# Two-layer trunk with mLSTM, banded attention, memory attention and gated channel mixing

A Trainium2 kernel in Tile, and a series of changes to it. Each change is traced through the code, then its result is given.

The kernel splits the fp32 operands of its large products into a high and a low `F32R` part and forms most such products from three matmuls that accumulate in PSUM. Most weights are loaded into `wr` tiles by the sync queue, split on Activation and Vector, and kept in three numbered blocks `wh0`/`wl0` to `wh2`/`wl2`, which `weight_tiles` takes in turn unless a call names one; the `sizes` entry of `wh2`, in a line left out, gives it one slot. Each `ChannelMixer` computes its first two hidden tiles by plain products, then runs the remaining ones through `step`, which uses block sums (`Forms`) while the previous tile finishes in `Tail`. The down products in `step` go to PSUM tiles of tag `tr`, are copied out by Activation, and are summed in DRAM by accumulating DMAs. Semaphores and slots follow from the recorded accesses, and inside `tc.manual_schedule` the PE, Activation and Vector queues keep the order of the code.

## The inputs

The reference program's inputs, by name, type and shape:

~~~text
x: float32 [1, 512, 1024]
mem: float32 [1, 256, 1024]
norm_mix_g: float32 [2, 1024]
norm_ffn_g: float32 [2, 1024]
a_w_in: float32 [1, 1024, 3336]
a_gate_b: float32 [1, 8]
a_conv_w: float32 [1, 4, 1536]
a_conv_b: float32 [1, 1536]
a_head_g: float32 [1, 768]
a_w_out: float32 [1, 1024, 1024]
kv_norm_g: float32 [1024]
w_kv: float32 [1024, 1536]
b_w_in: float32 [1, 1024, 1024]
b_rel_bias: float32 [1, 12, 192]
b_w_out: float32 [1, 1024, 1024]
mem_w_kv: float32 [2, 1024, 512]
ffn_w_up: float32 [2, 1024, 5632]
ffn_conv_w: float32 [2, 3, 2816]
ffn_conv_b: float32 [2, 2816]
ffn_w_down: float32 [2, 2816, 1024]
final_g: float32 [1024]
~~~

## The kernel

This version passes the check below. Parts that the changes do not touch are left out, as marked.

~~~python
from contextlib import ExitStack
from itertools import islice
import concourse.bass as bass
import concourse.tile as tile
from concourse import mybir
from concourse._compat import with_exitstack
from concourse.masks import make_identity
F32 = mybir.dt.float32
F32R = mybir.dt.float32r
I32 = mybir.dt.int32
AF = mybir.ActivationFunctionType
ALU = mybir.AluOpType
AX = mybir.AxisListType
P = 128
D = 1024
S = 512
KT = D // P
TT = S // P
MEM = 256
AW = 768
AH = 4
DH = AW // AH
BH = 12
HD = 64
DFF = 2816
RW = 640
FT = DFF // P
EPS = 1e-6
NEG = -1e30
BIG = 3e38
VECS = (
    (("gmix", 16), ("gffn", 16), ("gkv", 8), ("cw", 48), ("cb", 12), ("hg", 6)),
    (("fw0", 66), ("fb0", 22)),
    (("fw1", 66), ("fb1", 22)),
)
PLAIN, LAST, LATE = 2, 6, 8
LOADS = [(0, 2, 0, 4), (0, 2, 4, 6), (0, 2, 6, 8)]
LOADS += [(2, 4, 2 * i, 2 * i + 2) for i in range(4)]
LOADS += [(4 * g, 4 * g + 4, 2 * i, 2 * i + 2) for g in (1, 2, 3) for i in range(4)]
EARLY, BEHIND_NORM = ({4: 1, 5: 1}, {5: 1, 7: 1}), (2, 2)
LATE_ROW = {11: 2, 12: 3, 13: 4, 14: 5, 15: 0, 16: 1, 17: 6, 18: 7}
UNITS = {PLAIN + i: tuple((i, j) for j in range(*LOADS[i][2:])) for i in range(len(LOADS))}
H = S // 2
def f(ap):
    return ap.bitcast(F32)
@with_exitstack
def trunk(
    ctx: ExitStack,
    tc: tile.TileContext,
    x,
    mem,
    vecs,
    a_w_in,
    a_gate_b,
    a_w_out,
# ... lines 56 to 64 left out
):
    nc = tc.nc
    V, A, G = nc.vector, nc.scalar, nc.gpsimd
    cpool = ctx.enter_context(tc.tile_pool(name="cpool", bufs=1))
    pool = ctx.enter_context(tc.tile_pool(name="pool", bufs=1))
    psum = ctx.enter_context(tc.tile_pool(name="psum", bufs=1, space=bass.MemoryType.PSUM))
    HALF = 16
# ... lines 72 to 74 left out
    bufs = {tag: n for tag, (n, _) in sizes.items()}
    pbufs = {"mm": 3, "sc": 3, "tr": 2}
    count = [0]
    dram = ctx.enter_context(tc.tile_pool(name="dram", bufs=1, space=bass.MemoryType.DRAM))
    def sb(tag, shape, dtype=F32):
        count[0] += 1
        return pool.tile(shape, dtype, tag=tag, name=f"{tag}{count[0]}", bufs=bufs[tag])
    def ps(tag):
        count[0] += 1
        return psum.tile([P, S], F32, tag=tag, name=f"p{tag}{count[0]}", bufs=pbufs[tag])
    for tag, (n, size) in sizes.items():
        pool.tile([P, size], F32, tag=tag, name=f"first_{tag}", bufs=n)
    smalls = [0]
    def small(n=4, dtype=F32):
        smalls[0] += 1
        i = smalls[0] % 26
        return sb("s0" if i < 6 else "s1" if i < 12 else "s2", [P, 16], dtype)[:, :n]
    ident = cpool.tile([P, P], F32, name="ident")
    make_identity(nc, ident)
    ones = cpool.tile([P, P], F32, name="ones")
    V.memset(ones, 1.0)
    onesr = cpool.tile([P, P], F32R, name="onesr")
    V.tensor_copy(onesr, ones)
    maskf = cpool.tile([P, P], F32, name="maskf")
# ... lines 99 to 103 left out
    eps = cpool.tile([P, 1], F32, name="eps")
    V.memset(eps, EPS)
    mcf = cpool.tile([P, 3, 2], F32, name="mcf")
    V.memset(mcf, 0.0)
    V.memset(mcf[:, 0, 0:1], 1.0)
    V.memset(mcf[:HD, 1, 0:1], 1.0)
    V.memset(mcf[HD:, 1, 1:2], 1.0 / HD)
    V.memset(mcf[:HD, 2, 1:2], 1.0 / HD)
    V.memset(mcf[HD:, 2, 0:1], 1.0)
    HEADS = (slice(0, HD), slice(HD, P))
    pin = tc.keep_in_program_order
    def split(hi, lo, src, on_act=True, pinned=False):
        high = A.copy(hi, src) if on_act else V.tensor_copy(hi, src)
        low = V.tensor_tensor(out=lo, in0=src, in1=f(hi), op=ALU.subtract)
        if pinned:
            pin(high)
            pin(low)
        return high, low
    def load(src, a, b, extra=None):
        n = b + (extra.shape[-1] if extra is not None else 0)
        raw = sb("wr", [P, D])[:, : a * n].rearrange("p (a b) -> p a b", a=a)
        if isinstance(src, list):
            for i, one in enumerate(src):
                nc.sync.dma_start(raw[:, i, :], one)
        else:
            nc.sync.dma_start(raw[:, :, :b], src)
        if extra is not None:
            nc.sync.dma_start(raw[:, :, b:], extra)
        return raw
    turn = [0]
    def weight_tiles(a, b, block=None):
        i = turn[0] % 3 if block is None else block
        turn[0] = i + 1
        tiles = []
        for tag in ("wh", "wl"):
            t = sb(f"{tag}{i}", [P, D + HALF * (i < 2)], F32R)
            at = HALF if i < 2 and (block is None) == (tag == "wh") else 0
            tiles.append(t[:, at : at + a * b].rearrange("p (a b) -> p a b", a=a))
        return tiles
    def parts(raw, pinned=False, block=None):
        _, a, b = raw.shape
        hi, lo = weight_tiles(a, b, block)
        split(hi, lo, raw, pinned=pinned)
        return hi, lo
    def halves(raw):
        _, a, b = raw.shape
        return weight_tiles(a, b)
    def weights(*args):
        return parts(load(*args))
    def rows(w, c0, n, k0=0, k1=None):
        k1 = k1 if k1 is not None else w.shape[0] // P
        return w[k0 * P : k1 * P, c0 : c0 + n].rearrange("(k p) c -> p k c", p=P)
    def mm3(o, lh, ll, rh, rl, first, last, more=False):
        nc.tensor.matmul(o, lh, rh, start=first, stop=False, skip_group_check=more)
        nc.tensor.matmul(o, lh, rl, start=False, stop=False, skip_group_check=more)
        nc.tensor.matmul(o, ll, rh, start=False, stop=last, skip_group_check=more)
    def project(w, c0, act, tag="mm", parts=None):
        n = len(act)
        wh, wl = parts or weights(rows(w, c0, P), n, P)
        o = ps(tag)
        for k in range(n):
            mm3(o, wh[:, k, :], wl[:, k, :], act[k][0], act[k][1], k == 0, k == n - 1)
            yield
        return o
    def run(gen):
        while True:
            try:
                next(gen)
            except StopIteration as end:
                return end.value
    def chain(*gens):
        for g in gens:
            yield from g
    def pair_of(a, b):
        first = yield from a
        second = yield from b
        return first, second
    def weave(job, filler, each, lead=0):
        due = lead
        for n in chain([0], job):
            due += each if n is None else each * n
            while due >= 1:
                due -= 1
                next(filler, None)
    def until(there, filler):
        while not there():
            next(filler)
    def rsqrt(y, v):
        n = v.shape[-1]
# ... lines 193 to 200 left out
    def diagonal(c):
        cs = [small(TT, F32R) for _ in range(2)]
        split(*cs, c, on_act=False)
        dgs = []
        for c in cs:
# ... lines 206 to 211 left out
            )
            dgs.append(dg)
        return dgs
    def spread(dgs, tag):
        o = ps(tag)
        for i, dg in enumerate(dgs):
            nc.tensor.matmul(o, onesr, dg, start=i == 0, stop=i == 1)
        return o
    def logarithms():
        pin(A.preload_act_table_set("natural_log_exp_and_others"))
    class Norm:
        def __init__(self):
            self.acc = self.row = None
        def add(self, t):
            if self.acc is None:
                self.acc = sb("rb", [P, S])
                A.activation(self.acc, t, AF.Square)
            else:
                sq = sb("t", [P, S])
                A.activation(sq, t, AF.Square)
                V.tensor_add(self.acc, self.acc, sq)
        def finish(self):
            parts = [sb("t", [P, S], F32R) for _ in range(2)]
            self.split = split(*parts, self.acc)
            yield 7.4
            o = ps("sc")
            for i, part in enumerate(parts):
                nc.tensor.matmul(o, onesr, part, start=i == 0, stop=i == 1)
            v, r, t = sb("rb", [P, S]), sb("t", [P, S]), sb("t", [P, S])
            A.activation(t, o, AF.Ln, scale=1.0 / D, bias=eps)
            V.tensor_scalar(v, o, 1.0 / D, EPS, op0=ALU.mult, op1=ALU.add)
            A.activation(r, t, AF.Exp, scale=-0.5)
            A.activation(t, r, AF.Square)
            yield 4
            V.scalar_tensor_tensor(t, t, -0.5, v, op0=ALU.mult, op1=ALU.mult)
            self.row = sb("rb", [P, S])
            V.scalar_tensor_tensor(self.row, t, 1.5, r, op0=ALU.add, op1=ALU.mult)
        def scale(self, o):
            v, r, t, self.col = small(), small(), small(), small()
            V.tensor_scalar(v, o, 1.0 / D, EPS, op0=ALU.mult, op1=ALU.add)
            A.activation(t, o, AF.Ln, scale=1.0 / D, bias=eps)
            A.activation(r, t, AF.Exp, scale=-0.5)
            V.tensor_mul(t, r, r)
            V.scalar_tensor_tensor(t, t, -0.5, v, op0=ALU.mult, op1=ALU.mult)
            V.scalar_tensor_tensor(self.col, t, 1.5, r, op0=ALU.add, op1=ALU.mult)
        def diagonals(self):
            self.dg = diagonal(self.col)
        def spread(self):
            b = spread(self.dg, "sc")
            self.row = sb("rb", [P, S])
            V.tensor_copy(self.row, b)
    def scaled(t, g):
        hi, lo = sb("u", [P, S], F32R), sb("u", [P, S], F32R)
        A.activation(hi, t, AF.Copy, scale=g)
        V.scalar_tensor_tensor(lo, t, g, f(hi), op0=ALU.mult, op1=ALU.subtract)
        return hi, lo
    col = {}
    raw_vectors = {}
    def load_vectors(i, stage=None, copy=V.tensor_copy):
        n = sum(k for _, k in VECS[i])
        at = sum(k for group in VECS[:i] for _, k in group)
        if stage != 1:
            raw_vectors[i] = sb("t", [P, P])
            nc.sync.dma_start(raw_vectors[i][:n, :], vecs[at : at + n, :])
        if stage != 0:
            tp = ps("tr")
            nc.tensor.transpose(tp[:, :n], raw_vectors[i][:n, :], ident[:n, :n])
            cols = cpool.tile([P, n], F32, name=f"cols{i}")
# ... lines 280 to 284 left out
    gateb = cpool.tile([P, 2 * AH], F32, name="gateb")
    spill = [dram.tile([P, D], F32, name=f"memkv{l}") for l in range(2)]
    memr = [sb("u", [P, S]).rearrange("p (m c) -> p m c", m=2) for _ in range(KT // 2)]
    kvraw = [sb("u", [P, S]) for _ in range(KT)]
    for k in range(KT):
        if k % 2 == 0:
            src = mem[:, k * P : (k + 2) * P].rearrange("(m p) c -> p m c", p=P)
            nc.sync.dma_start(memr[k // 2], src)
        nc.sync.dma_start(kvraw[k], mem_w_kv[0][k * P : (k + 1) * P, :])
    xw = [sb("pt", [P, 5 * S]) for _ in range(2)]
    xr = [xw[T // 2][:, (T % 2) * D : (T % 2 + 1) * D] for T in range(TT)]
    kraw1 = [load(rows(mem_w_kv[1], 0, MEM, 4 * u, 4 * u + 4), 4, MEM) for u in range(2)]
    load_vectors(0, 0)
    for T in range(TT):
        nc.sync.dma_start(xr[T], x[T * P : (T + 1) * P, :])
    nc.sync.dma_start(gateb, bass.AP(tensor=a_gate_b.tensor, offset=a_gate_b.offset, ap=[[0, P], [1, 2 * AH]]))
    vraw1 = [load(rows(mem_w_kv[1], MEM, MEM, 4 * u, 4 * u + 4), 4, MEM) for u in range(2)]
    def key_products(os_, wh, wl, k0):
        for k in range(wh.shape[1]):
            for i, o in enumerate(os_):
                c = slice(i * P, (i + 1) * P)
                mm3(o, wh[:, k, c], wl[:, k, c], *memT[k0 + k], k0 + k == 0, k0 + k == KT - 1)
    def value_products(os_, wh, wl, k0):
        for k in range(wh.shape[1]):
            for m, o in enumerate(os_):
                lh, ll = (t[:, m * P : (m + 1) * P] for t in memT[k0 + k])
                mm3(o, lh, ll, wh[:, k, :], wl[:, k, :], k0 + k == 0, k0 + k == KT - 1)
    def value_products_by_parts(os_, wh, wl, k0):
        n = wh.shape[1]
        for part, w in ((0, wh), (1, wh), (0, wl)):
            for k in range(n):
                for m, o in enumerate(os_):
                    a = memT[k0 + k][part][:, m * P : (m + 1) * P]
                    first = k0 + k == 0 and part == 0 and w is wh
                    nc.tensor.matmul(o, a, w[:, k, :], start=first, stop=w is wl and k0 + k == KT - 1)
    kept = []
    def store():
        for o, t in kept:
            pin(G.dma_start(o, t))
        kept.clear()
    def keep(l, i, os_, copy=V.tensor_copy):
        t = sb("u", [P, S])
        for c, o in enumerate(os_):
            copy(t[:, c * MEM : (c + 1) * MEM], o)
        kept.append((spill[l][:, i * S : (i + 1) * S], t))
    def two_banks(*tags):
        return [ps(tag)[:, :MEM] for tag in tags]
# ... lines 332 to 334 left out
    def square(T, c, on_act):
        sq, xc, sm = sb("t", [P, S]), xr[T][:, c * S : (c + 1) * S], ss[:, c, T : T + 1]
        if on_act:
            A.activation(sq, xc, AF.Square, accum_out=sm)
        else:
            V.tensor_tensor_reduce(
                out=sq, in0=xc, in1=xc, scale=1.0, scalar=0.0, op0=ALU.mult, op1=ALU.add, accum_out=sm
            )
    def x_tile(j):
        tp = ps(("sc", "tr")[j % 2])
        for T in range(TT):
            nc.tensor.transpose(tp[:, T * P : (T + 1) * P], xr[T][:, j * P : (j + 1) * P], ident)
        xT.append(sb("fh" if j < KT // 2 else "fl", [P, S]))
        A.copy(xT[j], tp)
    acts, scaled_x = [], []
    xspill = dram.tile([KT, P, S], F32, name="xspill")
    def x_scaled(j):
        scaled_x.append(sb("t", [P, S]))
        pin(
            V.scalar_tensor_tensor(
                scaled_x[j], xT[j], col["gmix"][:, j : j + 1], norm.row, op0=ALU.mult, op1=ALU.mult
            )
        )
        acts.append((sb("u", [P, S], F32R), sb("u", [P, S], F32R)))
        A.copy(acts[j][0], scaled_x[j])
    def x_low(j):
        V.tensor_tensor(out=acts[j][1], in0=scaled_x[j], in1=f(acts[j][0]), op=ALU.subtract)
    def reload_x():
        for j in range(KT):
            xT[j] = sb("fh" if j < KT // 2 else "fl", [P, S])
            tc.keep_in_program_order(nc.sync.dma_start(xT[j], xspill[j]))
    def value_weights(hf, u):
        n = AW // 2
        ex = rows(a_w_in, 4 * AW, 2 * AH, 2 * u, 2 * u + 2) if hf else None
        return load(rows(a_w_in, 2 * AW + hf * n, n, 2 * u, 2 * u + 2), 2, n, ex)
    with tc.manual_schedule(engines={mybir.EngineType.PE, mybir.EngineType.Activation, mybir.EngineType.DVE}):
        logarithms()
        w = ps("mm")
        def warm(n):
            for _ in range(n):
                nc.tensor.matmul(w[:, :P], ones, ones, start=True, stop=True)
        def memory_rows(q, tag, ks):
            tp = ps(tag)
            for i in ks:
                for m in range(2):
                    nc.tensor.transpose(
                        tp[:, (2 * i + m) * P : (2 * i + m + 1) * P], memr[q][:, m, i * P : (i + 1) * P], ident
                    )
            return tp
        def high_low():
            return [sb("u", [P, S], F32R) for _ in range(2)]
        def step(products, os_, k, order):
            for a, b in order:
                for i, o in enumerate(os_):
                    c = slice(i * P, (i + 1) * P)
                    st, mv = kv[k][a], memT[k][b]
                    first, last = (k, (a, b)) == (0, order[0]), (k, (a, b)) == (KT - 1, order[-1])
                    if products == "keys":
                        nc.tensor.matmul(o, st[:, c], mv, start=first, stop=last)
                    else:
                        nc.tensor.matmul(o, mv[:, c], st[:, MEM:], start=first, stop=last)
# ... lines 396 to 399 left out
        for pair in parts_of:
            for i in range(2):
                memT.append([t[:, i * MEM : (i + 1) * MEM] for t in pair])
        def low(pair, src, c):
            V.tensor_tensor(out=pair[1][:, c], in0=src[:, c], in1=f(pair[0])[:, c], op=ALU.subtract)
        first, second = slice(0, MEM), slice(MEM, S)
# ... lines 406 to 472 left out
    def head_queries(t, scale=1.0):
        qs, ls = ([sb("u", [P, S], F32R) for _ in range(2)] for _ in range(2))
        for h, r in enumerate(HEADS):
            G.memset(f(ls[h])[HEADS[1 - h], :], 0.0)
            A.activation(qs[h][r, :], t[r, :], AF.Copy, scale=scale)
            V.scalar_tensor_tensor(ls[h][r, :], t[r, :], scale, f(qs[h])[r, :], op0=ALU.mult, op1=ALU.subtract)
        for h, r in enumerate(HEADS):
            A.copy(qs[h][HEADS[1 - h], :], f(qs[h])[r, :])
        return qs, ls
    def head_keys(t):
        ks = [sb("u", [P, S], F32R) for _ in range(2)]
        for h, r in enumerate(HEADS):
            A.copy(ks[h][r, :], t[r, :])
            V.tensor_tensor(out=ks[h][HEADS[1 - h], :], in0=t[r, :], in1=f(ks[h])[r, :], op=ALU.subtract)
        return ks
    def head_scores(o, h, q, tsl, k, c, first, keys_first=False):
        for i, part in enumerate(q):
            a, b = part[h][:, tsl], k[h][:, c]
            if keys_first:
                a, b = b, a
            nc.tensor.matmul(o, a, b, start=first and i == 0, stop=i == 1)
# ... lines 494 to 504 left out
    def values(outs):
        s, t = sb("t", [P, S]), sb("t", [P, S])
        for o, r in zip(outs, HEADS):
            A.copy(t[r, :], o[HD:, :])
            V.tensor_tensor(out=s[r, :], in0=o[:HD, :], in1=t[r, :], op=ALU.add)
        hi, lo = sb("u", [P, S], F32R), sb("u", [P, S], F32R)
        split(hi, lo, s)
        return hi, lo
    def queries(o, row):
        if row is None:
            return head_queries(o, HD**-0.5)
        q = sb("t", [P, S])
        V.scalar_tensor_tensor(q, o, HD**-0.5, row, op0=ALU.mult, op1=ALU.mult)
        return head_queries(q)
    def scores(outs, q, tsl, k, c):
        for h in range(2):
            head_scores(outs[h], h, q, tsl, k, c, True)
    def memory_attention(q, kv, hp, mixes):
# ... lines 523 to 527 left out
        def softmax(T2):
            ss = [ps("sc").rearrange("p (t m) -> p t m", t=2) for _ in range(2)]
            for i in range(2):
                T = 2 * T2 + i
                scores([s[:, i, :] for s in ss], q, slice(T * P, (T + 1) * P), k, slice(hp * MEM, (hp + 1) * MEM))
                yield
            for h in range(2):
                mx, sm = small(2), small(2)
                V.tensor_reduce(mx, ss[h], axis=AX.X, op=ALU.max, negate=True)
                e = sb("t", [P, S]).rearrange("p (t m) -> p t m", t=2)
                for i in range(2):
# ... lines 539 to 544 left out
        def transposed(T2):
            for h in range(2):
# ... lines 547 to 550 left out
                tsl = slice(2 * T2 * P, 2 * (T2 + 1) * P)
                split(pth[h][:, :, tsl], ptl[h][:, :, tsl], tp.rearrange("p a t c -> p a (t c)"))
                yield
        yield from softmax(0)
# ... lines 555 to 558 left out
        for h in range(2):
            o2 = ps("tr")
            outs.append(o2)
            for i, (a, p) in enumerate(((0, pth), (0, ptl), (1, pth), (1, ptl))):
                nc.tensor.matmul(o2, vs[a][:, 2 * hp + h, :], p[h][:, a, :], start=i == 0, stop=i == 3)
# ... lines 564 to 566 left out
    class OutProjection:
        def __init__(self, w, mixes, *groups):
            self.w, self.mixes, self.o = w, mixes, {}
            self.groups, self.n = groups, [0] * len(groups)
        def part(self, g, *ks):
            j0, j1, tag = self.groups[g]
            if j0 not in self.o:
                self.o.update((j, ps(tag)) for j in range(j0, j1))
            cols = slice(j0 * P, j1 * P)
            wh, wl = weights([self.w[k * P : (k + 1) * P, cols] for k in ks], len(ks), (j1 - j0) * P)
            for i, k in enumerate(ks):
                self.n[g] += 1
                for j in range(j0, j1):
                    c = slice((j - j0) * P, (j - j0 + 1) * P)
                    mm3(self.o[j], wh[:, i, c], wl[:, i, c], *self.mixes[k], self.n[g] == 1, self.n[g] == KT)
                    yield
        def finish(self, mixer):
            logarithms()
            norm = mixer.norm
            for j in range(KT):
                o = self.o[j] if j in self.o else run(project(self.w, j * P, self.mixes))
                V.tensor_add(xT[j], xT[j], o)
                pin(G.dma_start(xspill[j], xT[j]))
                norm.add(xT[j])
                mixer.act.append(scaled(xT[j], mixer.gain[:, j : j + 1]))
                for _ in range(EARLY[mixer.l].get(j, 0)):
                    next(mixer.forms)
    class ChannelMixer:
        def __init__(self, l, gain, beside):
            self.l, self.act, self.norm, self.gain, self.beside = l, [], Norm(), gain, beside
            self.forms = self.block_sums()
            self.w, self.fw, self.fb = ffn_w_up[l], col[f"fw{l}"], col[f"fb{l}"]
            self.hid, self.down, self.loaded = [], {}, set()
            self.y = dram.tile([KT, P, S], F32, name=f"without_row{l}")
        def taps(self, j, acc, src):
            for c in (1, 0):
                n = 2 - c
                V.scalar_tensor_tensor(
                    acc[:, n:], src[:, : S - n], self.fw[:, c * FT + j : c * FT + j + 1], acc[:, n:],
                    op0=ALU.mult, op1=ALU.add,
                )
                yield
        def last_tap(self, j, acc, src):
            A.activation(
                acc, src, AF.Identity, scale=self.fw[:, 2 * FT + j : 2 * FT + j + 1], bias=self.fb[:, j : j + 1]
            )
        def keep(self, t):
            hi, lo = sb("u", [P, S], F32R), sb("u", [P, S], F32R)
            split(hi, lo, t)
            self.hid.append((hi, lo))
        def weights_of(self, j, up):
            return weights(rows(self.w, j * P + (0 if up else DFF), P), KT, P)
        def plain_chain(self, j, up, w=None):
            return project(self.w, j * P + (0 if up else DFF), self.act, "sc" if up else "mm", w)
        def plain_gate(self, j, og):
            acc, src = sb("t", [P, S]), sb("t", [P, S])
            V.tensor_tensor(out=src, in0=og, in1=self.norm.row, op=ALU.mult)
            self.last_tap(j, acc, src)
            for _ in self.taps(j, acc, src):
                pass
            A.activation(acc, acc, AF.Silu)
            return acc
        def plain_end(self, acc, ou):
            V.tensor_tensor(out=acc, in0=ou, in1=acc, op=ALU.mult)
            self.keep(acc)
        def block_sums(self):
            self.sums = []
            for k in range(KT // 2):
                b1, b2 = sb("u", [P, S]), sb("u", [P, S])
                for t, i in ((b1, k), (b2, k + KT // 2)):
                    A.activation(t, xT[i], AF.Copy, scale=self.gain[:, i : i + 1])
                forms = []
                ta, tb = sb("t", [P, S]), sb("t", [P, S])
                for o, x, y in (
                    (ta[:, :H], b1[:, H:], b1[:, :H]),
                    (ta[:, H:], b2[:, H:], ta[:, :H]),
                    (tb[:, :H], b2[:, H:], b1[:, H:]),
                    (tb[:, H:], b2[:, :H], ta[:, H:]),
                ):
                    V.tensor_tensor(out=o, in0=x, in1=y, op=ALU.subtract)
                for t in (ta, tb):
                    hi, lo = sb("u", [P, S], F32R), sb("u", [P, S], F32R)
                    split(hi, lo, t)
                    forms += [(hi[:, :H], lo[:, :H]), (hi[:, H:], lo[:, H:])]
                self.sums.append(forms)
                yield
        def load_down(self, q):
            k0, k1, j0, j1 = LOADS[q]
            return load(rows(ffn_w_down[self.l], j0 * P, (j1 - j0) * P, k0, k1), k1 - k0, (j1 - j0) * P)
        def down_products(self, q, j):
            k0, k1, j0, _ = LOADS[q]
            w = self.down[q]
            o = ps("tr")
            c = slice((j - j0) * P, (j - j0 + 1) * P)
            for k in range(k0, k1):
                mm3(o, w[0][:, k - k0, c], w[1][:, k - k0, c], *self.hid[k], k == k0, k == k1 - 1)
            return q, j, o
        def add(self, q, j, o):
            k0, k1, _, _ = LOADS[q]
            t = sb(("bias", "t")[self.l], [P, S])
            A.copy(t, o)
            if k0:
                G.dma_start((self.y if k1 <= LATE else xspill)[j], t, accum_op=ALU.add)
            else:
                G.dma_start(self.y[j], t)
        def load_late(self, j):
            t = sb("bias", [P, S])
            nc.sync.dma_start(t, self.y[j])
            return t
        def late_row(self, j, t):
            V.tensor_mul(t, t, self.norm.row)
            G.dma_start(xspill[j], t, accum_op=ALU.add)
        def buffers(self):
            self.raw = sb("pt", [P, 5 * S])
            self.s = sb("pt", [P, 5 * S])
        def load_pair(self, j):
            k = (j % 2) * D
            gate = self.raw[:, k : k + D].rearrange("p (a b) -> p a b", a=KT)
            nc.sync.dma_start(gate, rows(self.w, DFF + j * P, P))
            return load(rows(self.w, j * P, P), KT, P), gate
        def products(self, o, w, act, first=False):
            n = KT // 2
            for k in range(n):
                mm3(o[:, :H], w[0][:, k], w[1][:, k], *act[k], first and k == 0, k == n - 1, True)
        def b(self, i, t):
            n = KT // 2
            return [tuple(x[:, t * H : (t + 1) * H] for x in p) for p in self.act[i * n : (i + 1) * n]]
        def t(self, i):
            return [p[i - 1] for p in self.sums]
        def first_plain(self):
            both = pair_of(self.plain_chain(0, False), self.plain_chain(0, True))
            weave(self.norm.finish(), both, 1)
            self.turn = -(turn[0] + 2) % 3
            turn[0] += self.turn
            self.next_gate = self.weights_of(1, False)
            for _ in range(BEHIND_NORM[self.l]):
                next(self.forms)
            og, ou = run(both)
            self.plain_end(self.plain_gate(0, og), ou)
        def second_plain(self):
            og = run(self.plain_chain(1, False, self.next_gate))
            ou = run(self.plain_chain(1, True))
            prep = Forms(self, PLAIN)
            high, low = self.norm.split
            with tc.issue_after(high.ins), tc.issue_after(low.ins):
                prep.split_up()
                prep.sums()
                prep.split_second()
                acc = self.plain_gate(1, og)
                prep.sum_third()
                prep.split_sums()
                prep.sum_fourth()
                prep.split_gate()
            return prep, (acc, ou)
        def later(self, prep, plain):
            tail = None
            with tc.manual_schedule(
                engines={mybir.EngineType.PE, mybir.EngineType.Activation, mybir.EngineType.DVE}
            ):
                for j in range(PLAIN, FT):
                    self.beside()
                    tail, prep = self.step(j, prep, Forms(self, j + 1) if j + 1 < FT else None, tail, plain)
            for part in (
                tail.last_block, tail.scaled, tail.first_tap, tail.scaled_up,
                tail.second_tap, tail.third_tap, tail.silu, tail.gated, tail.split,
            ):
                part()
        def step(self, j, w, nxt, tail, plain):
            def then(o, *names):
                for name in names if o is not None else ():
                    getattr(o, name)()
            def sum_products(o, r, w, i):
                self.products(r, w, self.t(i))
                A.copy(o, r[:, :H])
            new = Tail(self, j)
            late = self.load_late(LATE_ROW[j]) if j in LATE_ROW else None
            then(tail, "last_block", "scaled")
            w.split_fourth()
            then(tail, "scaled_up")
            r1, r2, new.r3 = ps("mm"), ps("mm"), ps("sc")
            new.up, new.u3, new.pre = sb("t", [P, S]), sb("t", [P, S]), sb("t", [P, S])
            self.products(r1, w.a11, self.b(0, 0), True)
            A.copy(new.up[:, :H], r1[:, :H])
            if tail is None:
                self.plain_end(*plain)
                w.split_down()
            then(tail, "first_tap", "second_tap", "third_tap")
            self.products(r2, w.a12, self.b(1, 0), True)
            V.tensor_tensor(out=new.up[:, :H], in0=new.up[:, :H], in1=r2[:, :H], op=ALU.add)
            sum_products(new.up[:, H:], r1, w.s2, 2)
            then(tail, "silu")
            then(nxt, "sums")
            self.products(new.r3, w.s1, self.t(1), True)
            then(tail, "gated")
            then(nxt, "split_second", "sum_third")
            sum_products(new.u3[:, :H], r1, w.s3, 3)
            then(tail, "split")
            then(nxt, "split_up")
            V.tensor_tensor(out=new.pre[:, H:], in0=new.u3[:, :H], in1=new.r3[:, :H], op=ALU.add)
            w.down_products(0, 2)
            then(nxt, "split_sums", "sum_fourth")
            w.add_down(0)
            then(nxt, "split_gate")
            w.add_down(1)
            then(nxt, "split_down")
            sum_products(new.pre[:, :H], r1, w.a22, 4)
            w.down_products(2, 4)
            self.products(new.r3, w.s4, self.b(1, 1))
            w.add_down(2)
            w.add_down(3)
            if late is not None:
                self.late_row(LATE_ROW[j], late)
            return new, nxt
    class Forms:
        def __init__(self, mixer, j):
            self.mixer = mixer
            self.units = UNITS.get(j, ())
            self.up, self.gate = mixer.load_pair(j)
            self.o = []
            self.raw_down = {q: mixer.load_down(q) for q, _ in dict(self.units).items() if q not in mixer.loaded}
            mixer.loaded.update(self.raw_down)
            self.s13 = mixer.s[:, :D].rearrange("p (a b) -> p a b", a=KT)
            self.s24 = mixer.s[:, D : 2 * D].rearrange("p (a b) -> p a b", a=KT)
        def halves(self, t):
            n = KT // 2
            return t[:, :n], t[:, n:]
        def form(self, src):
            hi, lo = (sb(tag, [P, S], F32R).rearrange("p (a b) -> p a b", a=KT // 2) for tag in ("fh", "fl"))
            split(hi, lo, src)
            return hi, lo
        def sub(self, o, x, y, op=ALU.subtract):
            V.tensor_tensor(out=o, in0=x, in1=y, op=op)
        def sums(self):
            a21, a22 = self.halves(self.gate)
            s1, s2 = self.halves(self.s13)[0], self.halves(self.s24)[0]
            self.sub(s1, a21, a22, ALU.add)
            self.sub(s2, s1, self.halves(self.up)[0])
        def split_second(self):
            self.s2 = self.form(self.halves(self.s24)[0])
        def sum_third(self):
            self.sub(self.halves(self.s13)[1], self.halves(self.up)[0], self.halves(self.gate)[0])
        def split_up(self):
            self.a11, self.a12 = zip(*(self.halves(t) for t in parts(self.up, block=0)))
        def split_sums(self):
            self.s1, self.s3 = zip(*(self.halves(t) for t in parts(self.s13, block=1)))
        def sum_fourth(self):
            s2, s4 = self.halves(self.s24)
            self.sub(s4, self.halves(self.up)[1], s2)
        def split_down(self):
            for q, raw in self.raw_down.items():
                self.mixer.down[q] = parts(raw)
        def split_gate(self):
            self.a22 = self.form(self.halves(self.gate)[1])
        def split_fourth(self):
            self.s4 = self.form(self.halves(self.s24)[1])
        def down_products(self, a, b):
            self.o += [self.mixer.down_products(*u) for u in self.units[a:b]]
        def add_down(self, i):
            if i < len(self.units):
                self.mixer.add(*self.o[i])
    class Tail:
        def __init__(self, mixer, j):
            self.mixer, self.j = mixer, j
        def last_block(self):
            c = self.up[:, H:]
            V.tensor_tensor(out=c, in0=c, in1=self.r3[:, :H], op=ALU.add)
        def scaled(self):
            V.tensor_mul(self.pre, self.pre, self.mixer.norm.row)
        def scaled_up(self):
            if self.j >= LATE:
                V.tensor_mul(self.up, self.up, self.mixer.norm.row)
        def first_tap(self):
            self.acc = sb("t", [P, S])
            self.mixer.last_tap(self.j, self.acc, self.pre)
            self.taps = self.mixer.taps(self.j, self.acc, self.pre)
        def second_tap(self):
            next(self.taps)
        def third_tap(self):
            next(self.taps)
        def silu(self):
            A.activation(self.acc, self.acc, AF.Silu)
        def gated(self):
            V.tensor_tensor(out=self.acc, in0=self.up, in1=self.acc, op=ALU.mult)
        def split(self):
            self.mixer.keep(self.acc)
    def channel_mixer(mixer):
        mixer.first_plain()
        mixer.buffers()
        prep, plain = mixer.second_plain()
        run(mixer.forms)
        mixer.later(prep, plain)
        reload_x()
        return mixer.hid[FT - LAST :]
    def pair(t):
        return bass.AP(tensor=t.tensor, offset=t.offset, ap=[list(t.ap[0]), [DH + P, 2], [1, DH]])
    act = acts
    w_in = a_w_in
    ic = cpool.tile([P, TT, AH], F32, name="ic")
    lf = cpool.tile([P, TT, AH], F32, name="lf")
    gt = cpool.tile([P, TT, 2 * AH], F32, name="gt")
    vh = [[None] * TT for _ in range(2)]
    vl = [[None] * TT for _ in range(2)]
    def value_columns(hf):
        n = AW // 2
        os_ = [ps(t) for t in ("mm", "mm", "mm", "sc")]
        for u in range(4):
            if hf:
                wh, wl = vw.pop()
                for j in range(2 * u + 2, min(2 * u + 4, KT)):
                    if j < KT - 1:
                        x_scaled(j + 1)
                    x_low(j)
                    if j == 2 * u + 2:
                        vw.append(parts(value_weights(1, u + 1), pinned=True))
            else:
                wh, wl = parts(value_weights(0, u))
            nn = wh.shape[-1]
            for i in range(2):
                k = 2 * u + i
                for T in range(TT):
                    lh, ll = (t[:, T * P : (T + 1) * P] for t in act[k])
                    mm3(os_[T][:, :nn], lh, ll, wh[:, i, :], wl[:, i, :], k == 0, k == KT - 1)
                    yield
        for T in range(TT):
# ... lines 891 to 894 left out
            G.memset(f(lo)[:, DH : DH + P], 0.0)
            split(pair(hi), pair(lo), os_[T][:, :n].rearrange("p (a b) -> p a b", a=2))
            vh[hf][T], vl[hf][T] = hi, lo
    fg = gt[:, :, AH:]
    e, u, c, r = (cpool.tile([P, TT, AH], F32, name=f"gate{i}") for i in range(4))
    tot = cpool.tile([AH, 16], F32, name="tot")
    acol = cpool.tile([P, TT, AH], F32, name="acol")
    floor2 = cpool.tile([P, TT, AH], F32, name="floor2")
    NEXT = 4
    RO = [0, 512, 896, 1152, 1280]
    exponents = dram.tile([TT, AH, S], F32, name="exponents")
    order = [(h, s) for h in range(AH) for s in range(TT)]
    spreads = {}
    def spread_exponents(i):
        if i < len(order):
            h, s = order[i]
            row = exponents[s, h : h + 1, s * P :]
            spreads[h, s] = sb("bias", [P, S])[:, : S - s * P]
            src = bass.AP(tensor=row.tensor, offset=row.offset, ap=[[0, P], [1, S - s * P]])
            pin(G.dma_start(spreads[h, s], src))
    def gate_rows():
        V.tensor_copy(ic, gt[:, :, :AH])
# ... lines 917 to 922 left out
        yield
        pin(V.tensor_mul(c, c, r))
        V.tensor_tensor(out=lf, in0=lf, in1=c, op=ALU.subtract)
        V.scalar_tensor_tensor(lf, fg, 0.0, lf, op0=ALU.min, op1=ALU.subtract)
# ... lines 927 to 997 left out
    hg = cpool.tile([P, 6], F32, name="hg")
    V.tensor_scalar(hg, col["hg"], 0.5, None, op0=ALU.mult)
    def o_tile(j):
        o = yield from project(w_in, 3 * AW + j * P, act)
        t = sb("u", [P, S])
        A.activation(t, o, AF.Tanh, scale=0.5)
        V.tensor_scalar(t, t, hg[:, j : j + 1], hg[:, j : j + 1], op0=ALU.mult, op1=ALU.add)
        return t
    qs, ks, og = [None] * 6, [None] * 6, [None] * 6
    def a_tiles(*js):
        for j in js:
            qs[j] = yield from qk_tile(j)
            ks[j] = yield from qk_tile(6 + j)
        for j in js:
            og[j] = yield from o_tile(j)
    memq = [None] * 2
    def a_memory_queries(hp):
        memq[hp] = queries((yield from project(w_in, 4 * AW + 2 * AH + hp * P, act)), None)
# ... lines 1016 to 1040 left out
        def products(s):
            if not nums:
                nums.extend(ps("tr") for _ in range(2))
            for o, c in zip(nums, (3 * P, 2 * P) if odd else (0, P)):
                mm3(
                    o[:, s * P :], vh[hp][s][:, c : c + P], vl[hp][s][:, c : c + P],
                    pt[:, RO[s] : RO[s + 1]], pt[:, 1280 + RO[s] : 1280 + RO[s + 1]], s == 0, s == TT - 1,
                )
            yield
# ... lines 1050 to 1112 left out
    def bias_rows():
        i = len(reps)
        rep = dram.tile([P, RW], F32, name=f"rep{i}")
        src = bass.AP(tensor=b_rel_row.tensor, offset=b_rel_row.offset + i * RW, ap=[[0, P], [1, RW]])
        tc.keep_in_program_order(G.dma_start(rep, src))
        corner = bass.AP(tensor=rep.tensor, offset=rep.offset + P - 1 + S - HD, ap=[[RW - 1, HD], [1, HD]])
        tc.keep_in_program_order(G.dma_start(corner, maskf[HD:, :HD]))
        reps.append(rep)
    def more_rows():
        if len(reps) < BH:
            bias_rows()
# ... lines 1124 to 1141 left out
    def hi_at(pt, s, T, n=1):
        return pt[:, s * 640 + (T + 1) * P : s * 640 + (T + 1 + n) * P]
    def lo_at(pt, s, T, n=1):
        return pt[:, (3 - s) * 640 + (T - s) * P : (3 - s) * 640 + (T - s + n) * P]
    def blocks(pt, o, step, n):
        a = pt[:, o : o + P]
        return bass.AP(tensor=a.tensor, offset=a.offset, ap=[list(a.ap[0]), [step, n], [1, P]])
    def project_pair(j):
        def times_row(o):
            t = sb("t", [P, S])
            V.tensor_tensor(out=t, in0=o, in1=norm.row, op=ALU.mult)
            return t
# ... lines 1154 to 1223 left out
    def b_memory_queries(hp):
        memq[hp] = queries((yield from project(b_w_in, AW + hp * P, act)), norm.row)
# ... lines 1226 to 1253 left out
    def token_major(T, hf):
        tp = ps("tr")
        for i in range(4):
            nc.tensor.transpose(tp[:, i * P : (i + 1) * P], xT[4 * hf + i][:, T * P : (T + 1) * P], ident)
        xt[T][hf] = sb("u", [P, S])
        A.copy(xt[T][hf], tp)
# ... lines 1260 to 1342 left out
def kernel(**inputs):
# ... lines 1344 to 1348 left out
    for name, a in _layout(inputs).items():
        a = _np.ascontiguousarray(a)
        arrays[f"in_{name}_dram"] = a
        args.append(nc.dram_tensor(f"in_{name}_dram", a.shape, mybir.dt.from_np(a.dtype), kind="ExternalInput").ap())
    args.append(nc.dram_tensor("out_0_dram", (S, D), F32, kind="ExternalOutput").ap())
# ... lines 1354 to 1358 left out
~~~

## The check

Each version is built for the chip and then run in the instruction-level simulator with its race detector on. The run must end, and the outputs must be finite and agree with the reference within bounds. A version can fail by a data race (a PSUM bank conflict among them), a semaphore race, a deadlock, NaN or inf, wrong values, a read of memory that it has not written, or a refusal by the build. The simulator fills memory that was never written with NaN and refuses most reads of bytes that still belong to an earlier tile. Tile gives a tile its slot at its first write; tiles of one tag take their slots in the order in which the code first writes them, while other ready work may be reordered; a deadlock over slots is found when the kernel is built.

## Change 1, to the kernel above

~~~diff
--- before.py
+++ after.py
@@ -40,7 +40,7 @@
 EARLY, BEHIND_NORM = ({4: 1, 5: 1}, {5: 1, 7: 1}), (2, 2)
 LATE_ROW = {11: 2, 12: 3, 13: 4, 14: 5, 15: 0, 16: 1, 17: 6, 18: 7}
 UNITS = {PLAIN + i: tuple((i, j) for j in range(*LOADS[i][2:])) for i in range(len(LOADS))}
-H = S // 2
+H, SENT = S // 2, 5
 def f(ap):
     return ap.bitcast(F32)
 @with_exitstack
@@ -118,7 +118,6 @@
         if pinned:
             pin(high)
             pin(low)
-        return high, low
     def load(src, a, b, extra=None):
         n = b + (extra.shape[-1] if extra is not None else 0)
         raw = sb("wr", [P, D])[:, : a * n].rearrange("p (a b) -> p a b", a=a)
@@ -222,17 +221,24 @@
     class Norm:
         def __init__(self):
             self.acc = self.row = None
-        def add(self, t):
-            if self.acc is None:
+        def add(self, t, sent=False, new=False):
+            if self.acc is None or new:
+                if new:
+                    self.first = self.acc
                 self.acc = sb("rb", [P, S])
                 A.activation(self.acc, t, AF.Square)
             else:
                 sq = sb("t", [P, S])
                 A.activation(sq, t, AF.Square)
-                V.tensor_add(self.acc, self.acc, sq)
+                if sent:
+                    pin(G.dma_start(self.acc, sq, accum_op=ALU.add))
+                else:
+                    V.tensor_add(self.acc, self.acc, sq)
+        def join(self):
+            V.tensor_add(self.acc, self.acc, self.first)
         def finish(self):
             parts = [sb("t", [P, S], F32R) for _ in range(2)]
-            self.split = split(*parts, self.acc)
+            split(*parts, self.acc)
             yield 7.4
             o = ps("sc")
             for i, part in enumerate(parts):
@@ -707,31 +713,31 @@
             og = run(self.plain_chain(1, False, self.next_gate))
             ou = run(self.plain_chain(1, True))
             prep = Forms(self, PLAIN)
-            high, low = self.norm.split
-            with tc.issue_after(high.ins), tc.issue_after(low.ins):
-                prep.split_up()
-                prep.sums()
-                prep.split_second()
-                acc = self.plain_gate(1, og)
-                prep.sum_third()
-                prep.split_sums()
-                prep.sum_fourth()
-                prep.split_gate()
-            return prep, (acc, ou)
-        def later(self, prep, plain):
+            prep.split_up()
+            prep.sums()
+            prep.split_second()
+            acc = self.plain_gate(1, og)
+            prep.sum_third()
+            prep.split_sums()
+            self.plain_end(acc, ou)
+            prep.sum_fourth()
+            prep.split_gate()
+            prep.split_down()
+            return prep
+        def later(self, prep):
             tail = None
             with tc.manual_schedule(
                 engines={mybir.EngineType.PE, mybir.EngineType.Activation, mybir.EngineType.DVE}
             ):
                 for j in range(PLAIN, FT):
                     self.beside()
-                    tail, prep = self.step(j, prep, Forms(self, j + 1) if j + 1 < FT else None, tail, plain)
+                    tail, prep = self.step(j, prep, Forms(self, j + 1) if j + 1 < FT else None, tail)
             for part in (
                 tail.last_block, tail.scaled, tail.first_tap, tail.scaled_up,
                 tail.second_tap, tail.third_tap, tail.silu, tail.gated, tail.split,
             ):
                 part()
-        def step(self, j, w, nxt, tail, plain):
+        def step(self, j, w, nxt, tail):
             def then(o, *names):
                 for name in names if o is not None else ():
                     getattr(o, name)()
@@ -747,9 +753,6 @@
             new.up, new.u3, new.pre = sb("t", [P, S]), sb("t", [P, S]), sb("t", [P, S])
             self.products(r1, w.a11, self.b(0, 0), True)
             A.copy(new.up[:, :H], r1[:, :H])
-            if tail is None:
-                self.plain_end(*plain)
-                w.split_down()
             then(tail, "first_tap", "second_tap", "third_tap")
             self.products(r2, w.a12, self.b(1, 0), True)
             V.tensor_tensor(out=new.up[:, :H], in0=new.up[:, :H], in1=r2[:, :H], op=ALU.add)
@@ -763,15 +766,25 @@
             then(tail, "split")
             then(nxt, "split_up")
             V.tensor_tensor(out=new.pre[:, H:], in0=new.u3[:, :H], in1=new.r3[:, :H], op=ALU.add)
-            w.down_products(0, 2)
+            if j > PLAIN:
+                w.down_products(0, 2)
             then(nxt, "split_sums", "sum_fourth")
-            w.add_down(0)
+            if j > PLAIN:
+                w.add_down(0)
             then(nxt, "split_gate")
-            w.add_down(1)
-            then(nxt, "split_down")
+            if j > PLAIN:
+                w.add_down(1)
+                then(nxt, "split_down")
             sum_products(new.pre[:, :H], r1, w.a22, 4)
-            w.down_products(2, 4)
+            if j > PLAIN:
+                w.down_products(2, 4)
             self.products(new.r3, w.s4, self.b(1, 1))
+            if j == PLAIN:
+                w.down_products(0, 2)
+                w.add_down(0)
+                w.add_down(1)
+                w.down_products(2, 4)
+                then(nxt, "split_down")
             w.add_down(2)
             w.add_down(3)
             if late is not None:
@@ -852,9 +865,9 @@
     def channel_mixer(mixer):
         mixer.first_plain()
         mixer.buffers()
-        prep, plain = mixer.second_plain()
+        prep = mixer.second_plain()
         run(mixer.forms)
-        mixer.later(prep, plain)
+        mixer.later(prep)
         reload_x()
         return mixer.hid[FT - LAST :]
     def pair(t):
~~~

The change moves `plain_end` and the first `split_down` into `second_plain`, drops the `tc.issue_after` edges and `split`'s return value, delays the down products at `j == PLAIN`, and adds unused options to `Norm.add`. Two things are to be checked: whether the tiles in `self.down` keep their `wh`/`wl` slots until both delayed `w.down_products` calls read them, and whether `second_plain`'s tiles all get slots without the `tc.issue_after` edges.

`prep.split_sums()` uses `block=1` and leaves `turn[0]` at 2, so `prep.split_down()` puts `self.down[0]` in `wh2`/`wl2`. The next taker of block 2 is `then(nxt, "split_down")`, written below both `w.down_products` calls at `j == PLAIN`. The four units of `LOADS[0]` need four `tr` tiles against two slots. Units 2 and 3 wait for the `A.copy(t, o)` of `add_down(0)` and `add_down(1)`, which precede `split_down` on Activation. All four units therefore read the block before it changes hands.

The `tc.issue_after` edges only fixed an issue order; data dependences come from the tiles themselves. The order of first writes stays the same in each tag: `t` gets `acc` and `src`, `fh`/`fl` get `split_second` and then `split_gate`, and `u` gets `plain_end`'s pair after that of column 0 and before any `Tail.split`. The `xT` tiles that share `fh`/`fl` are read by four `block_sums` bodies, two from `EARLY` and two from `BEHIND_NORM`, all written before `second_plain`. Between `plain_end`'s new place and its old one the printed lines hold no last read of a `u` tile. Each slot is thus freed by earlier work.

Verdict: it passes the check.

Result: the version passed the check.

## Change 2, on top of change 1

~~~diff
--- before.py
+++ after.py
@@ -37,10 +37,10 @@
 LOADS = [(0, 2, 0, 4), (0, 2, 4, 6), (0, 2, 6, 8)]
 LOADS += [(2, 4, 2 * i, 2 * i + 2) for i in range(4)]
 LOADS += [(4 * g, 4 * g + 4, 2 * i, 2 * i + 2) for g in (1, 2, 3) for i in range(4)]
-EARLY, BEHIND_NORM = ({4: 1, 5: 1}, {5: 1, 7: 1}), (2, 2)
+EARLY, BEHIND_NORM = ({4: 1, 5: 1}, {7: 1}), (1, 1)
 LATE_ROW = {11: 2, 12: 3, 13: 4, 14: 5, 15: 0, 16: 1, 17: 6, 18: 7}
 UNITS = {PLAIN + i: tuple((i, j) for j in range(*LOADS[i][2:])) for i in range(len(LOADS))}
-H, SENT = S // 2, 5
+H = S // 2
 def f(ap):
     return ap.bitcast(F32)
 @with_exitstack
@@ -156,9 +156,9 @@
         nc.tensor.matmul(o, lh, rh, start=first, stop=False, skip_group_check=more)
         nc.tensor.matmul(o, lh, rl, start=False, stop=False, skip_group_check=more)
         nc.tensor.matmul(o, ll, rh, start=False, stop=last, skip_group_check=more)
-    def project(w, c0, act, tag="mm", parts=None):
+    def project(w, c0, act, tag="mm"):
         n = len(act)
-        wh, wl = parts or weights(rows(w, c0, P), n, P)
+        wh, wl = weights(rows(w, c0, P), n, P)
         o = ps(tag)
         for k in range(n):
             mm3(o, wh[:, k, :], wl[:, k, :], act[k][0], act[k][1], k == 0, k == n - 1)
@@ -620,19 +620,26 @@
             hi, lo = sb("u", [P, S], F32R), sb("u", [P, S], F32R)
             split(hi, lo, t)
             self.hid.append((hi, lo))
-        def weights_of(self, j, up):
-            return weights(rows(self.w, j * P + (0 if up else DFF), P), KT, P)
-        def plain_chain(self, j, up, w=None):
-            return project(self.w, j * P + (0 if up else DFF), self.act, "sc" if up else "mm", w)
-        def plain_gate(self, j, og):
+        def plain(self, j):
+            gate = project(self.w, DFF + j * P, self.act)
+            up = project(self.w, j * P, self.act, "sc")
+            if self.norm.row is None:
+                both = pair_of(gate, up)
+                weave(self.norm.finish(), both, 1)
+                for _ in range(BEHIND_NORM[self.l]):
+                    next(self.forms)
+                og, ou = yield from both
+            else:
+                og = yield from gate
+                ou = None
             acc, src = sb("t", [P, S]), sb("t", [P, S])
             V.tensor_tensor(out=src, in0=og, in1=self.norm.row, op=ALU.mult)
             self.last_tap(j, acc, src)
             for _ in self.taps(j, acc, src):
                 pass
             A.activation(acc, acc, AF.Silu)
-            return acc
-        def plain_end(self, acc, ou):
+            if ou is None:
+                ou = yield from up
             V.tensor_tensor(out=acc, in0=ou, in1=acc, op=ALU.mult)
             self.keep(acc)
         def block_sums(self):
@@ -699,33 +706,16 @@
             return [tuple(x[:, t * H : (t + 1) * H] for x in p) for p in self.act[i * n : (i + 1) * n]]
         def t(self, i):
             return [p[i - 1] for p in self.sums]
-        def first_plain(self):
-            both = pair_of(self.plain_chain(0, False), self.plain_chain(0, True))
-            weave(self.norm.finish(), both, 1)
-            self.turn = -(turn[0] + 2) % 3
-            turn[0] += self.turn
-            self.next_gate = self.weights_of(1, False)
-            for _ in range(BEHIND_NORM[self.l]):
-                next(self.forms)
-            og, ou = run(both)
-            self.plain_end(self.plain_gate(0, og), ou)
-        def second_plain(self):
-            og = run(self.plain_chain(1, False, self.next_gate))
-            ou = run(self.plain_chain(1, True))
-            prep = Forms(self, PLAIN)
+        def later(self):
+            prep, tail = Forms(self, PLAIN), None
             prep.split_up()
             prep.sums()
             prep.split_second()
-            acc = self.plain_gate(1, og)
             prep.sum_third()
             prep.split_sums()
-            self.plain_end(acc, ou)
             prep.sum_fourth()
+            prep.split_down()
             prep.split_gate()
-            prep.split_down()
-            return prep
-        def later(self, prep):
-            tail = None
             with tc.manual_schedule(
                 engines={mybir.EngineType.PE, mybir.EngineType.Activation, mybir.EngineType.DVE}
             ):
@@ -755,6 +745,8 @@
             A.copy(new.up[:, :H], r1[:, :H])
             then(tail, "first_tap", "second_tap", "third_tap")
             self.products(r2, w.a12, self.b(1, 0), True)
+            if j == PLAIN:
+                w.down_products(0, 2)
             V.tensor_tensor(out=new.up[:, :H], in0=new.up[:, :H], in1=r2[:, :H], op=ALU.add)
             sum_products(new.up[:, H:], r1, w.s2, 2)
             then(tail, "silu")
@@ -769,22 +761,13 @@
             if j > PLAIN:
                 w.down_products(0, 2)
             then(nxt, "split_sums", "sum_fourth")
-            if j > PLAIN:
-                w.add_down(0)
+            w.add_down(0)
             then(nxt, "split_gate")
-            if j > PLAIN:
-                w.add_down(1)
-                then(nxt, "split_down")
+            w.add_down(1)
+            then(nxt, "split_down")
             sum_products(new.pre[:, :H], r1, w.a22, 4)
-            if j > PLAIN:
-                w.down_products(2, 4)
+            w.down_products(2, 4)
             self.products(new.r3, w.s4, self.b(1, 1))
-            if j == PLAIN:
-                w.down_products(0, 2)
-                w.add_down(0)
-                w.add_down(1)
-                w.down_products(2, 4)
-                then(nxt, "split_down")
             w.add_down(2)
             w.add_down(3)
             if late is not None:
@@ -863,11 +846,14 @@
         def split(self):
             self.mixer.keep(self.acc)
     def channel_mixer(mixer):
-        mixer.first_plain()
+        weave(mixer.plain(0), mixer.forms, 0.0625)
         mixer.buffers()
-        prep = mixer.second_plain()
+        skips = -(turn[0] + 2 * (PLAIN - 1)) % 3
+        for j in range(1, PLAIN):
+            turn[0] += j <= skips
+            weave(mixer.plain(j), mixer.forms, 0.0625)
         run(mixer.forms)
-        mixer.later(prep)
+        mixer.later()
         reload_x()
         return mixer.hid[FT - LAST :]
     def pair(t):
~~~

The change replaces `first_plain` and `second_plain` with a `plain` generator woven with `mixer.forms`, moves preparation into `later`, and at `j == PLAIN` issues `w.down_products(0, 2)` before the second block sum. Two things are to be checked: whether `w.down_products(2, 4)` can finish while `nxt`'s `split_down` awaits its `wh`/`wl` slots, and whether all of `self.sums` is written before `later` under the new `EARLY` and `BEHIND_NORM`.

At `j == PLAIN` the two units of `w.down_products(0, 2)` fill both `tr` slots. On Activation `w.add_down(0)` and `w.add_down(1)` stand ahead of `then(nxt, "split_down")`, and each `A.copy(t, o)` frees one slot. `split_down` then waits until units 2 and 3 have read block 2. Just ahead of them on PE are the `w.a22` products into `r1`, whose previous reader, the copy into `new.u3[:, :H]`, also precedes `split_down`. The two units take the freed slots and finish their reads; nothing they need stands behind `split_down`.

`block_sums` has `KT // 2` = 4 bodies. `EARLY` and `BEHIND_NORM` run two and one for `l` = 0, one and one for `l` = 1. In `plain(0)`, `finish` draws 11 of 16 steps, so the outer `weave` sees 5 × 0.0625 and advances nothing. `plain(1)` gives 16 × 0.0625 = 1, one more body. The totals are four and three, and `run(mixer.forms)` drains the generator before `mixer.later()`. All of `self.sums` is written by then.

Verdict: it passes the check.

Result: the version passed the check.

## Change 3, on top of change 1

~~~diff
--- before.py
+++ after.py
@@ -593,8 +593,10 @@
                 o = self.o[j] if j in self.o else run(project(self.w, j * P, self.mixes))
                 V.tensor_add(xT[j], xT[j], o)
                 pin(G.dma_start(xspill[j], xT[j]))
-                norm.add(xT[j])
+                norm.add(xT[j], sent=j < SENT, new=j == SENT)
                 mixer.act.append(scaled(xT[j], mixer.gain[:, j : j + 1]))
+                if j == KT - 1:
+                    norm.join()
                 for _ in range(EARLY[mixer.l].get(j, 0)):
                     next(mixer.forms)
     class ChannelMixer:
@@ -774,7 +776,7 @@
             then(nxt, "split_gate")
             if j > PLAIN:
                 w.add_down(1)
-                then(nxt, "split_down")
+            then(nxt, "split_down")
             sum_products(new.pre[:, :H], r1, w.a22, 4)
             if j > PLAIN:
                 w.down_products(2, 4)
@@ -784,7 +786,6 @@
                 w.add_down(0)
                 w.add_down(1)
                 w.down_products(2, 4)
-                then(nxt, "split_down")
             w.add_down(2)
             w.add_down(3)
             if late is not None:
~~~

The change adds early squares to `self.acc` by accumulating DMA with a second accumulator joined at the end, and moves `nxt`'s `split_down` at `j == PLAIN` ahead of `w.down_products`. Two things are to be checked: whether the reads that free `split_down`'s `wh`/`wl` slots can all run without waiting on work queued behind it, and whether `self.first` holds every sent square when `join` reads it.

`prep.split_down()` placed `self.down[0]` in block 2, since `split_sums` leaves `turn[0]` at 2, and `wh2` holds one tile at a time. `nxt`'s `split_down` asks for the same block, which is free after four units of `LOADS[0]` have read it. At `PLAIN` all four are issued below that write, behind the `w.s4` products. Units 0 and 1 fill `tr`, whose `pbufs` entry is 2. Unit 2 needs the `A.copy(t, o)` of `add_down(0)`, and unit 3 that of `add_down(1)`.

The Trainium skill's page on PSUM calls ScalarE's queue strict FIFO, and both copies stand behind `split_down`'s `A.copy(hi, src)`. That copy waits for units 2 and 3, the units wait for `tr` slots, and the slots wait for copies queued behind it. No step can move.

As for the sum, `j` = 0 writes `self.acc` and `j` = 1 to 4 send four accumulating DMAs into it. All four name that tile, so `join`'s `V.tensor_add` depends on each. That place holds, but the circle over `wh2` and `tr` stops the build.

Verdict: it deadlocks.

Result: the version deadlocked.

~~~text
DeadlockException: Deadlock detected!
Tile wh2670_3328 (needed by I-3330, InstTensorCopy from kernel.py::116) is waiting for a slot of tag 'wh2' of pool 'pool' (bufs=1); all of that tag's slots are held by wh2650_3219.
Tile wr707_3565 (needed by I-3566, InstDMACopy from kernel.py::128) is waiting for a slot of tag 'wr' of pool 'pool' (bufs=3); all of that tag's slots are held by wr653_3231, wr680_3401, wr681_3403.
Tile ptr676_3377 (needed by I-3378, InstMatmult from kernel.py::156) is waiting for a slot of tag 'tr' of pool 'psum' (bufs=2); all of that tag's slots are held by ptr672_3357, ptr673_3364.
If the tiles on a line above must be live at the same time, raise bufs= for their tag or give some of them another tag.
  line 1368, in kernel: with tile.TileContext(nc) as tc:
~~~
